# A change to a kernel

A Trainium2 kernel in raw Bass. Each change is traced through the code before it is run; then its result is given, and at the end why.

## The inputs

From the reference program:

~~~python
D_MODEL = 1024
BATCH = 1
SEQ = 512
DEPTH = 2
RMS_EPS = 1e-6
L2_EPS = 1e-6
CHUNK = 64
CONV_K = 4
GDN_HEADS = 4
GDN_DK = 128
GDN_DV = 128
HGRN_HEADS = 4
HGRN_DK = 128
HGRN_DV = 128
RET_HEADS = 4
RET_DK = D_MODEL // RET_HEADS
RET_DV = 2 * RET_DK
ROPE_BASE = 10000.0
N_GROUPS = 4
EXPERTS_PER_GROUP = 4
N_EXPERTS = N_GROUPS * EXPERTS_PER_GROUP
D_EXPERT = 256
TOP_K_INNER = 2
N_EVEN = (DEPTH + 1) // 2
N_ODD = DEPTH // 2
GDN_QK_W = GDN_HEADS * GDN_DK
GDN_V_W = GDN_HEADS * GDN_DV
GDN_CONV_W = 2 * GDN_QK_W + GDN_V_W
HGRN_K_W = HGRN_HEADS * HGRN_DK
HGRN_V_W = HGRN_HEADS * HGRN_DV
EVEN_SPLITS = (GDN_CONV_W, GDN_V_W, GDN_HEADS, GDN_HEADS, HGRN_K_W, HGRN_K_W, HGRN_V_W, HGRN_V_W)
EVEN_IN = sum(EVEN_SPLITS)
EVEN_MIX_W = GDN_V_W + HGRN_V_W
RET_QK_W = RET_HEADS * RET_DK
RET_V_W = RET_HEADS * RET_DV
ODD_SPLITS = (RET_QK_W, RET_QK_W, RET_V_W, RET_V_W)
ODD_IN = sum(ODD_SPLITS)
ODD_MIX_W = RET_V_W
kernel_name = 'hybrid_gdn_hgrn2_retnet_hmoe'
def setup_inputs(seed: int = 0) -> dict:
    key = jax.random.key(seed)
    ks = jax.random.split(key, 24)
    f32 = jnp.float32
    def normal(k, shape, scale):
        return scale * jax.random.normal(k, shape, f32)
    def gain(k, shape):
        return 1.0 + 0.02 * jax.random.normal(k, shape, f32)
    dt = jnp.exp(jax.random.uniform(ks[6], (N_EVEN, GDN_HEADS), f32, math.log(1e-3), math.log(1e-1)))
    return {
        'x': normal(ks[0], (BATCH, SEQ, D_MODEL), 1.0),
        'norm_mix_w': gain(ks[1], (DEPTH, D_MODEL)),
        'norm_ffn_w': gain(ks[2], (DEPTH, D_MODEL)),
        'even_w_in': normal(ks[3], (N_EVEN, D_MODEL, EVEN_IN), D_MODEL ** -0.5),
        'gdn_conv_w': normal(ks[4], (N_EVEN, CONV_K, GDN_CONV_W), CONV_K ** -0.5),
        'gdn_a_log': jnp.log(jax.random.uniform(ks[5], (N_EVEN, GDN_HEADS), f32, 1.0, 16.0)),
        'gdn_dt_bias': dt + jnp.log(-jnp.expm1(-dt)),
        'gdn_norm_w': gain(ks[7], (N_EVEN, GDN_DV)),
        'hgrn_lb_logits': normal(ks[8], (DEPTH + 1, HGRN_K_W), 0.1),
        'hgrn_norm_w': gain(ks[9], (N_EVEN, HGRN_DV)),
        'even_w_out': normal(ks[10], (N_EVEN, EVEN_MIX_W, D_MODEL), EVEN_MIX_W ** -0.5),
        'odd_w_in': normal(ks[11], (N_ODD, D_MODEL, ODD_IN), D_MODEL ** -0.5),
        'ret_norm_w': gain(ks[12], (N_ODD, RET_DV)),
        'odd_w_out': normal(ks[13], (N_ODD, ODD_MIX_W, D_MODEL), ODD_MIX_W ** -0.5),
        'router_c_w': normal(ks[14], (DEPTH, D_MODEL, N_GROUPS), D_MODEL ** -0.5),
        'router_c_b': normal(ks[15], (DEPTH, N_GROUPS), 0.01),
        'router_f_w': normal(ks[16], (DEPTH, D_MODEL, N_EXPERTS), D_MODEL ** -0.5),
        'router_f_b': normal(ks[17], (DEPTH, N_EXPERTS), 0.01),
        'moe_w_gate_up': normal(ks[18], (DEPTH, N_EXPERTS, D_MODEL, 2 * D_EXPERT), D_MODEL ** -0.5),
        'moe_w_down': normal(ks[19], (DEPTH, N_EXPERTS, D_EXPERT, D_MODEL), D_EXPERT ** -0.5),
        'final_norm_w': gain(ks[20], (D_MODEL,)),
    }
def setup_inputs(seed=0):
    import zlib
    import numpy as np
    out = dict(_drawn_inputs(seed))
    spreads = {}
    factors = {'hgrn_lb_logits': 8.0,
     'ret_norm_w': 4.38,
     'router_c_b': 4.778,
     'router_f_b': 4.415,
     'final_norm_w': 2.957}
    for name, (base, spread) in spreads.items():
        noise = np.random.default_rng([zlib.crc32(name.encode()), seed]).standard_normal(out[name].shape)
        drawn = base * np.exp(spread * noise) if base else spread * noise
        out[name] = jnp.asarray(drawn.astype(out[name].dtype))
    for name, factor in factors.items():
        out[name] = (out[name] * factor).astype(out[name].dtype)
    return out
~~~

## The kernel

This version passes the check below. Parts that the changes do not touch are left out, as marked.

~~~python
from contextlib import ExitStack
import concourse.bass as bass
from concourse import mybir
import numpy as np
F32 = mybir.dt.float32
F32R = mybir.dt.float32r
I32 = mybir.dt.int32
I8 = mybir.dt.int8
BF16 = mybir.dt.bfloat16
U32 = mybir.dt.uint32
ALU = mybir.AluOpType
ACT = mybir.ActivationFunctionType
AX = mybir.AxisListType
P = 128
SEQ = 512
DM = 1024
NT = SEQ // P
KD = DM // P
NH = 4
# ... lines 20 to 24 left out
NE = 16
NG = 4
EPG = 4
# ... lines 28 to 33 left out
SLOT_TILES = NE + 7
EMPTY = 4096.0
LEVELS = (1, 2, 4, 8, 16, 32)
DVE_LO = range(26, 36)
# ... lines 38 to 47 left out
MOE_PIECE = (4 * 10, 4 * 26 + 6 * NE)
# ... lines 49 to 65 left out
def dve_splits_at(step):
    k = step[0]
    if k == "part" and step[1] == 7:
        at = splits_at(step) if step[3][0] > 0 else {0: [first_piece(7) + 2], 1: [first_piece(7) + 3]}.get(step[2], [])
    elif k == "piece" or k == "part" and step[3][0] == 0:
        at = [first_piece(step[1]) + step[2] + 2]
    else:
        at = []
    return [i for i in at if i in DVE_LO]
def raw_slot(i):
    for m in MOE_PIECE:
# ... lines 77 to 88 left out
def rot_index(db):
    return [b for b, (_, w, _) in enumerate(BLOCKS) if isinstance(w, tuple) and w[0] in ("rq", "rk")].index(db)
def rotary(i):
    if any(m <= i < m + 6 * NE for m in MOE_PIECE):
        return False
    which = BLOCKS[i // 4 if i < MOE_PIECE[0] else (i - 6 * NE) // 4][1]
# ... lines 95 to 97 left out
    return "dve" if kind.endswith("out") or isinstance(which, tuple) and which[0] != "rg" else "act"
def evac_count(db, t):
    return 4 * sum(evac_engine(b) == evac_engine(db) for b in range(db)) + t + 1
# ... lines 101 to 107 stand in the diff
    return {0: (0,), 1: (1, 2), 3: (3, 4), 5: (5, 6)}.get(c, ())
def schedule():
    s = [("norm", 0)]
# ... lines 111 to 115 left out
    def part(db, kp, *ts):
        return ("part", db, kp, ts)
# ... lines 118 to 129 left out
    s += [part(4, 0, 2, 3), ("X", 0), ("X", 1), part(4, 1, 0, 1), ("M", 0), ("M", 1)]
# ... lines 131 to 236 left out
def build(nc, a, out):
    ctx = ExitStack()
    with ctx:
# ... lines 240 to 248 left out
        X = sb("x", [P, NT, DM])
        HTH = sb("hT_hi", [P, KD, SEQ], F32R)
        HTL = sb("hT_lo", [P, KD, SEQ], F32R)
# ... lines 252 to 256 left out
        small = sb("small", [P, 420])
        wba_h = sb("wba_hi", [P, KD, 8], F32R)
        wba_l = sb("wba_lo", [P, KD, 8], F32R)
        S = sb("state", [P, 512])
# ... lines 261 to 266 left out
        idx = sb("slot_rows", [P, 2, SLOT_TILES], I32)
        cur = sb("cur_rows", [P, 4], U32)
        eid = sb("overflow_expert", [1, 8], I32)
        ps = ctx.enter_context(nc.psum_tensor("ps", [P, 8, 512], F32))
        def reg(off, n):
            return ar[:, off:off + n]
        def rounded(off, n):
            return ar_r[:, off:off + n]
        def v3(ap, k):
            return ap.rearrange("p (k n) -> p k n", k=k)
        ss = small[:, 0:4]
        ms = small[:, 4:8]
        rs = small[:, 8:12]
        mhalf, phalf = small[:, 12:28], small[:, 28:44]
        onec = small[:, 412:413]
# ... lines 282 to 359 left out
        def hrow(T):
            return reg(4096 + 1024 * T if T < 2 else 9216 + 1024 * (T - 2), 1024)
        def wb(n):
            return ps[:, 0:2, :].rearrange("p b n -> p (b n)") if n == 0 else reg(6144, 1024)
# ... lines 364 to 376 left out
        def s_(name):
            if name not in SEM:
                SEM[name] = sem(name)
            return SEM[name]
# ... lines 381 to 460 left out
        class Line:
# ... lines 462 to 471 left out
            def read(self, ins, name):
                assert SIDE[SIDE_AT[name]][1] == self.who, name
                assert SIDE_READ[name] == self.reads + 1, (name, SIDE_READ[name], self.reads)
                self.reads += 1
# ... lines 476 to 481 stand in the diff
            pair = ap.rearrange("p x (b u) -> p x b u", u=2 * s)
            return pair[:, :, :, 0:s], pair[:, :, :, s:2 * s]
        def level_made(n, pr):
            return 2 * n + pr + 1
        def cols(T, w=P):
            return slice(T * w, T * w + w)
        def mm3(dst, lh, ll, rh, rl, first, last):
            nc.tensor.matmul(dst, lh, rh, start=first, stop=False)
# ... lines 490 to 499 left out
        RO = 12288
        def bf(off, n):
# ... lines 502 to 516 stand in the diff
        above = v3(reg(RO + 1064, 48), NE)
        ovc, ovx, onesrow = (reg(RO + 1112 + 18 * n, NE + 1) for n in range(3))
        ovt = reg(RO + 1166, NE)
        slotf = reg(RO + 1182, 8)
        slots_u, slotA, slotB = (reg(RO + n, 8).bitcast(U32) for n in (1190, 1198, 2554))
        rw = v3(reg(RO + 1206, 160), 8)
        iotas = reg(RO + 1366, 43 + SLOT_TILES + P)
# ... lines 524 to 530 stand in the diff
        hotB = v3(bf(RO + 1868, 8 * P), 8)
# ... lines 532 to 537 stand in the diff
        nw = reg(RO + 2554 + 8, KD)
        w12 = small[:, 404:412]
        def overflow_flag(eng, l):
# ... lines 541 to 558 left out
        def _(sp):
            def load_x(T):
                sp.dma_start(X[:, T, :], a["x"][0].rearrange("(T p) d -> T p d", p=P)[T]).then_inc(s_(f"x_loaded{T}"), 16)
# ... lines 562 to 604 left out
            after = MOE_PIECE[0] + 6 * NE
# ... lines 606 to 621 left out
        def _(pool):
            L = Line(pool, "pool")
            def lo(i):
                if i >= NPIECE or lo_by_dve(i):
                    return
                pool.wait_ge(hi_done, i + 1)
                wait_spl_free(pool, i)
                pool.tensor_tensor(columns_of(i, wl[:, i % NSPL, :, :]), raw_columns(i), columns_of(i, wh[:, i % NSPL, :, :]).bitcast(F32),
                                   ALU.subtract).then_inc(lo_pool, 1)
            def first_lo(n):
                if n == 0:
                    for i in range(3):
                        lo(i)
            def rsqrt(dst, src, n, ready, count, on):
                pool.wait_ge(ready, count)
                pool.tensor_tensor(dst, src, mhalf[:, 0:n], ALU.pow).then_inc(on, 1)
            def norm_scale(n, T):
                pool.wait_ge(s_("norm_ss"), 4 * n + T + 1)
                L(pool.tensor_scalar(ms[:, T:T + 1], ss[:, T:T + 1], EPS, None, ALU.add))
                pool.tensor_tensor(rs[:, T:T + 1], ms[:, T:T + 1], mhalf[:, 0:1], ALU.pow).then_inc(s_("norm_r"), 1)
            def carry():
                pool.tensor_tensor(gate_cell[:, :], mhalf[:, 0:1], mhalf[:, 0:1], ALU.add)
            def moe(l):
                m = MOE_PIECE[l]
                last_row = pool.to_reg(SEQ - 1)
                last_pair_row = pool.to_reg(2 * SEQ - 1)
                pool.wait_ge(s_("rows_known"), l + 1)
# ... lines 649 to 651 left out
                def gather(par):
                    pool.indirect_dma_start(out=xg[:, par, :], out_offset=None, in_=hs_dram[l],
                                            in_offset=bass.IndirectOffsetOnAxis(ap=idx[:, 0, par:par + 1].bitcast(U32), axis=0),
# ... lines 655 to 660 stand in the diff
                    col = it * 2 + (2 + par)
                    col = slice(col, col + 1) if isinstance(col, int) else bass.ds(col, 1)
                    pool.tensor_copy(cur[:, par:par + 1], idx[:, 0, col].bitcast(U32)).then_inc(G, 1)
# ... lines 664 to 667 left out
                def scatter(it, par, g):
                    col = it * 2 + par
                    col = slice(col, col + 1) if isinstance(col, int) else bass.ds(col, 1)
                    pool.tensor_copy(cur[:, 2 + par:3 + par], idx[:, 1, col].bitcast(U32)).then_inc(G, 1)
                    pool.wait_ge(G, g)
# ... lines 673 to 680 left out
                for par in range(2):
                    gather_ahead(0, par)
                    pool.wait_ge(G, 32 * l + par + 1)
                    gather_now(0, par)
                def two_experts(it):
                    for par in range(2):
                        gather_ahead(it + 1, par)
                        pool.wait_ge(G, it * 4 + (32 * l + 2 * par + 3))
# ... lines 689 to 731 left out
            for step in SCHEDULE:
                if step[0] in ("piece", "part", "rows"):
                    for i in splits_at(step):
                        lo(i)
# ... lines 736 to 739 left out
                elif step[0] == "outnorm":
                    lo(first_piece(step[2]) + 5)
# ... lines 742 to 749 left out
                elif step[0] == "onorm":
                    w, Ts = step[1:]
                    n = len(Ts)
                    rsqrt(ors[:, 4 * Ts[0]:4 * Ts[0] + 4 * n], oss[:, 4 * Ts[0]:4 * Ts[0] + 4 * n], 4 * n, s_("o_ms"),
                          onorm_count(w, Ts), s_("o_r"))
                elif step[0] == "evac" and BLOCKS[step[1]][1] and isinstance(BLOCKS[step[1]][1], tuple) and BLOCKS[step[1]][1][0] == "rg":
# ... lines 756 to 762 stand in the diff
            A = Line(act, "act")
            dense_reads = [0]
            def hi(i):
# ... lines 766 to 773 left out
            def consts():
                act.wait_ge(s_("consts_loaded"), 16 * 10)
                A(act.activation(wba_h[:, :, :], wba_raw, ACT.Copy), s_("consts_split"))
                act.wait_ge(s_("lb_args"), 1)
                A(act.activation(lbt[:, 0:12], lbt[:, 0:12], ACT.Exp), s_("consts_split"))
            def square(n, T):
                act.wait_ge(*x_ready(n, T))
                A(act.activation(squares(n), X[:, T, :], ACT.Square, scale=DM ** -0.5, accum_out=ss[:, T:T + 1]), s_("norm_ss"))
            def transposed(n, T):
                for g in range(2):
                    name = ("hT", n, T, g)
                    tile_is_ready(act, name)
                    A(act.activation(HTH[:, 4 * g:4 * g + 4, cols(T)], v3(tile(name), 4), ACT.Copy), s_("hT_hi_made"))
# ... lines 787 to 806 left out
            def outnorm(l, db):
                n = 2 * l + 1
                def store(T):
                    if T < NT - 1:
                        act.wait_ge(s_("h_ready"), h_count(n, T))
                    act.dma_start(hs_dram[l].rearrange("(T p) d -> T p d", p=P)[T], hrow(T)).then_inc(s_(f"h_stored{T // 2}"), 16)
# ... lines 813 to 823 left out
                act.wait_ge(s_("norm_w_applied"), 2 * l + 2)
                act.wait_ge(s_("norm_r"), 4 * n + NT)
# ... lines 826 to 828 left out
            def load_wb(n):
                act.dma_start(wb(n), NORM_W[n].rearrange("(a n) -> a n", a=1).broadcast_to([P, DM])).then_inc(s_("wb_loaded"), 16)
# ... lines 831 to 898 left out
            def evac(db, ts_=tuple(range(4))):
# ... lines 900 to 944 left out
                elif kind == "odd_in":
                    nm, h = which
                    if nm in ("rq", "rk"):
                        half_of = rq_half if nm == "rq" else rk_half
                        for hh in range(2):
                            for c in range(2):
                                act.wait_ge(s_("rot_full"), 4 * rot_index(db) + 2 * hh + c + 1)
                                A(act.activation(half_of(hh, c, 0), rot_temp(hh, c), ACT.Copy), s_("rot_hi"))
                    elif nm == "rv":
                        if h > 0:
                            tile_is_ready(act, ("ro", h - 1, NT - 1))
                        for t in range(4):
                            src = dense_tile(db, t)
                            A(act.activation(rv_half(t, 0), src, ACT.Copy), s_("rv_hi"))
                    else:
                        act.wait_ge(s_("rot_ready"), 4 * (h // 2) + 4)
                        for t in range(4):
# ... lines 962 to 965 left out
                            A(act.activation(gt[:, t % 2, :], src, ACT.Silu), rd)
            def ro(h):
                for T in range(NT):
                    name = ("ro", h, T)
                    tile_is_ready(act, name)
                    A(act.activation(Y1[:, T, h * RDV:(h + 1) * RDV], tile(name), ACT.Copy))
                    if T == 0 and h > 0:
                        act.wait_ge(s_("ro_r"), h)
# ... lines 974 to 983 stand in the diff
                    act.activation(sg[:, par, :], ps[:, par, 0:FE], ACT.Silu).then_inc(s_("silu_done"), 1)
                xT_hi(l, 0, 0)
                hi(m + 4)
# ... lines 987 to 1027 left out
                with act.If(n > 0):
                    with act.Fori(0, 7) as j:
# ... lines 1030 to 1033 left out
                        act.activation(sg[:, 0, :], ps[:, 0, 0:FE], ACT.Silu).then_inc(s_(f"ov_silu{l}"), 1)
# ... lines 1035 to 1049 left out
            for step in SCHEDULE:
# ... lines 1051 to 1081 left out
                elif k == "X":
# ... lines 1083 to 1099 left out
                elif k == "evac":
                    if step[1] in (8, 24):
# ... lines 1102 to 1104 left out
                        for dst, src in ((Lst, a["c_Lst"]), (iotas, a["c_iota"]),
                                         (bias[:, 0:4], a["router_c_b"][l].rearrange("(a n) -> a n", a=1).broadcast_to([P, 4])),
                                         (bias[:, 4:20], a["router_f_b"][l].rearrange("(a n) -> a n", a=1).broadcast_to([P, NE])),
# ... lines 1108 to 1114 stand in the diff
                        evac(step[1])
                elif k == "yT":
                    yT(*step[1:])
# ... lines 1118 to 1124 left out
                elif k == "moe":
                    hi(MOE_PIECE[step[1]] + 3)
                    moe(step[1])
        @block.vector
        def _(dve):
            D = Line(dve, "dve")
            tt, ts, stt = dve.tensor_tensor, dve.tensor_scalar, dve.scalar_tensor_tensor
            def consts():
# ... lines 1133 to 1139 left out
                D(tt(v3(lbt[:, 0:12], 3), v3(lb3, 3), bc_m(lbs[:, 0:4], 3), ALU.subtract), s_("lb_args"))
# ... lines 1141 to 1153 left out
            def norm(n):
# ... lines 1155 to 1162 left out
                for T in range(NT):
# ... lines 1164 to 1168 left out
                    dve.wait_ge(s_("norm_r"), 4 * n + T + 1)
# ... lines 1170 to 1176 left out
            def scaled(l, T):
                n = 2 * l + 1
                dve.wait_ge(s_("norm_r"), 4 * n + T + 1)
                D(stt(hrow(T), X[:, T, :], rs[:, T:T + 1], wb(n), ALU.mult, ALU.mult), s_("h_ready"))
            def outnorm(l, db):
                c0 = BLOCKS[db][2]
                def add(T):
                    dve.wait_ge(dense_ready, 4 * db + T + 1)
                    x = X[:, T, c0:c0 + 512]
# ... lines 1186 to 1188 left out
                D(tt(rw, rw, nw.unsqueeze(2).broadcast_to([P, KD, 20]), ALU.mult), s_("norm_w_applied"))
                D(dve.tensor_copy(Lst_b, Lst))
                D(dve.memset(ones_b, 1.0))
                D(dve.memset(onesrow, 1.0))
                D(dve.memset(ovc[:, 0:1], 0.0))
                D(dve.memset(any80[:, 64:80], 0.0))
# ... lines 1195 to 1197 left out
                add(1)
                dve.wait_ge(s_("wb_loaded"), 16 * (2 * l + 1))
                scaled(l, 0)
# ... lines 1201 to 1211 stand in the diff
                    dve.wait_ge(s_("hT_hi_made"), hT_hi_count(nm))
                    hi, lo = (x[:, 4 * g:4 * g + 4, cols(T)] for x in ((HTH2, HTL2) if name[0:3] == ("yT", 1, 0) else (HTH, HTL)))
                    if name[0:2] == ("yT", 0):
                        D.read(stt(lo, v3(tile(nm), 4), head_w[:, g:g + 1], hi.bitcast(F32), ALU.mult, ALU.subtract), nm)
                    else:
                        D.read(tt(lo, v3(tile(nm), 4), hi.bitcast(F32), ALU.subtract), nm)
            def gate_inputs():
                tile_is_ready(dve, "ba_tok")
                t = v3(tile("ba_tok")[:, 0:64], 8)
                for n in range(2):
                    D(tt(v3(zsp, 8)[half(n), :, :], t[half(n), :, 4 + 2 * n:6 + 2 * n], bc_m(dtb[half(n), 2 * n:2 * n + 2], 8), ALU.add))
                D(dve.tensor_copy(v3(beta, 8)[half(0), :, :], t[half(0), :, 0:2]))
                D.read(dve.tensor_copy(v3(beta, 8)[half(1), :, :], t[half(1), :, 2:4]), "ba_tok")
                D(ts(spt, zsp, -1.0, None, ALU.mult))
                D(tt(esp, zsp, spt, ALU.max), s_("z_ready"))
            def bc_b(ap, n=CH):
                return ap.unsqueeze(2).broadcast_to([P, ap.shape[1], n])
            def of(g, n=8):
                return slice(n * g, n * g + n)
            def q_sums():
                tile_is_ready(dve, "nq")
                D.read(ts(qss, tile("nq")[:, 0:16], EPS, None, ALU.add), "nq")
                D(dve.reciprocal(rq2, qss), s_("qk_sums"))
            def k_sums():
                tile_is_ready(dve, "nk")
                D.read(ts(kss, tile("nk")[:, 0:16], EPS, None, ALU.add), "nk")
# ... lines 1238 to 1317 left out
            def oscale(w, Ts):
                dve.wait_ge(s_("o_r"), onorm_count(w, Ts))
# ... lines 1320 to 1328 left out
            def of_pair(ap, pr):
# ... lines 1330 to 1365 left out
            def lo(i):
                dve.wait_ge(hi_done, i + 1)
                wait_spl_free(dve, i)
                tt(wl[:, i % NSPL, :, :], raw_at(i), wh[:, i % NSPL, :, :].bitcast(F32), ALU.subtract).then_inc(lo_dve, 1)
            def dense_read_by_act(db, t):
                dve.wait_ge(dense_read["act"], evac_count(db, t))
            def evac(db, ts_=tuple(range(4))):
# ... lines 1373 to 1418 left out
                elif kind == "odd_in" and which[0] == "rv":
                    for t in range(4):
                        dve.wait_ge(s_("rv_hi"), 4 * which[1] + t + 1)
                        D(tt(rv_half(t, 1), ps[:, t, :], rv_half(t, 0).bitcast(F32), ALU.subtract), dense_read["dve"])
                elif kind == "odd_in" and which[0] == "rg":
                    h = which[1]
                    dve.wait_ge(s_("ro_r"), h + 1)
                    for t in range(4):
                        dense_read_by_act(db, t)
                        y = Y1[:, t, h * RDV:(h + 1) * RDV]
                        D(stt(y, y, ors[:, t:t + 1], gt[:, t % 2, :], ALU.mult, ALU.mult))
                        D(tt(y, y, rnw, ALU.mult), s_("g_used"))
                elif kind.endswith("out"):
                    for t in range(4):
                        dve.wait_ge(dense_ready, 4 * db + t + 1)
                        x = X[:, t, c0:c0 + 512]
                        D(tt(x, x, ps[:, t, :], ALU.add), dense_read["dve"])
            def score(h):
# ... lines 1437 to 1439 left out
                for J in range(NT):
# ... lines 1441 to 1443 left out
                    D(tt(hi, sc, DH[:, 0:n], ALU.mult))
                    D(tt(t, sc, DH[:, 0:n], ALU.mult))
                    D.read(tt(rat_half(J, 1), t, hi.bitcast(F32), ALU.subtract), ("sc", h, J))
# ... lines 1447 to 1497 stand in the diff
                D(tt(slotv, slotv, over, ALU.add))
                D(tt(sl8, oh, slotv.unsqueeze(2).broadcast_to([P, 4, 2, NE]), ALU.mult))
                D(dve.tensor_reduce(slotf, sl8.rearrange("p T j e -> p (T j) e"), AX.X, ALU.add))
                D(dve.tensor_copy(slots_u, slotf))
            def overflow_hot():
                n7 = SLOT_TILES - NE
# ... lines 1504 to 1511 stand in the diff
            def overflow_rows(l):
                dve.wait_ge(s_("r_rows"), 2 * l + 2)
                slot_rows(over_at, slice(NE, SLOT_TILES), None)
                D(tt(v3(cmp7, 7), bc_m(ovx[:, 1:NE + 1], 7), iota8[:, 0:7].unsqueeze(2).broadcast_to([P, 7, 16]), ALU.is_le))
                D(dve.tensor_reduce(eidf[:, 0:7], v3(cmp7, 7), AX.X, ALU.add))
                D(ts(eidf[:, 0:7], eidf[:, 0:7], float(NE - 1), None, ALU.min))
                D(dve.tensor_copy(eidf[:, 7:8], ovx[:, NE:NE + 1]))
                D(dve.tensor_copy(eid[:, :], eidf[0:1, :]), s_("slots_known"))
            def pair_weights(l):
                dve.wait_ge(s_("r_exp"), 2 * l + 2)
                D(dve.tensor_reduce(gp, r_a, AX.X, ALU.add))
                D(ts(mx, ed, 1.0, None, ALU.add))
                D(tt(gp, gp, mx, ALU.mult))
                w = v3(w12, 4)
                D(dve.reciprocal(w[:, :, 0], gp))
                D(tt(w[:, :, 1], w[:, :, 0], ed, ALU.mult))
            def xT_lo(l, e, par):
                for g in range(2):
                    dve.wait_ge(s_("xT_hi"), e * 2 + (32 * l + g + 1))
                    tt(HTL[:, 2 * par + g, :], ps[:, 4 + g, :], HTH[:, 2 * par + g, :].bitcast(F32), ALU.subtract).then_inc(s_("xT_lo"), 1)
            def moe(l):
                m = MOE_PIECE[l]
                route(l)
                def lo_in(n, it=0):
                    dve.wait_ge(hi_done, it * 12 + (n + 1))
                    tt(wl[:, n % NSPL, :, :], raw_at(in_turn(n, it)), wh[:, n % NSPL, :, :].bitcast(F32),
                       ALU.subtract).then_inc(lo_dve, 1)
                def gated(E, par):
# ... lines 1540 to 1547 stand in the diff
                lo_in(m + 5)
                xT_lo(l, 1, 1)
                lo_in(m + 6)
# ... lines 1551 to 1553 left out
                def expert(it, par):
# ... lines 1555 to 1558 left out
                    tt(HTL[:, 4 + par, 0:256], ps[:, 6, 0:256], HTH[:, 4 + par, 0:256].bitcast(F32), ALU.subtract)\
                        .then_inc(s_("aT_lo"), 1)
                    if not last or par == 0:
                        for j in (3, 4, 5, 6):
                            lo_in(b + j, it)
# ... lines 1564 to 1566 left out
                        lo_in(b + 7, it)
                        if not last:
                            lo_in(b + 8, it)
# ... lines 1570 to 1582 left out
            dve.memset(onec, 1.0).then_inc(s_("one_row_set"), 1)
# ... lines 1584 to 1651 left out
        def _(pe):
            mm = nc.tensor.matmul
# ... lines 1654 to 1687 left out
            def rawT(l, half, T):
                pe.wait_ge(dense_read["dve"], evac_count((8, 24)[l] + half, T))
                t = open_tile(("xT", l, half, T))
                for j in range(4):
                    c = 512 * half + P * j
                    ins = tr(t[:, cols(j)], X[:, T, c:c + P], ident[:, :])
                done(ins)
            def outnorm(l, db):
# ... lines 1696 to 1709 left out
                def logits(T, halves_of_row=(0, 1)):
                    for hf in halves_of_row:
                        if hf == 1:
# ... lines 1713 to 1719 stand in the diff
                rawT(l, 1, 0)
                finish(2)
                tile_is_read(pe, ("xT", l, 0, NT - 1))
                pe.wait_ge(s_("norm_w_applied"), 2 * l + 1)
                logits(0)
                rawT(l, 1, 1)
                finish(3, (2,))
# ... lines 1727 to 1736 stand in the diff
                        pe.wait_ge(s_("z_used"), 4 + T + 1)
                    else:
                        pe.wait_ge(s_("g_used"), 4 * (2 * kh + 1) + T + 1)
# ... lines 1740 to 1752 left out
            def ba_by_token():
                tile_is_read(pe, "ba")
                t = open_tile("ba_tok")
                for c in range(NC):
                    for n in range(2):
                        ins = mm(t[half(n), 8 * c:8 * c + 8], baT[:, CH * c:CH * c + CH], ident[0:8, 0:8], start=True, stop=True)
# ... lines 1759 to 1779 left out
            def piece(db, kp, part=tuple(range(NT))):
# ... lines 1781 to 1788 left out
                for t in part:
# ... lines 1790 to 1792 left out
                    for k2 in range(2):
                        k = 2 * kp + k2
                        first, last = kp == 0 and k2 == 0, kp == 3 and k2 == 1
# ... lines 1796 to 1887 left out
                tile_is_read(pe, ("X", g))
# ... lines 1889 to 2012 left out
            def ro(h):
                b = [b for b, x in enumerate(BLOCKS) if x[1] == ("rv", h)][0]
# ... lines 2015 to 2029 left out
            def warm(n):
                for _ in range(n):
                    mm(ps[:, 3, :], HTH[:, 7, 0:P], HTH[:, 6, :], start=True, stop=True)
            def slots_to_rows(dst, token, nobody, hot):
                mm(dst, ones_b, nobody, start=True, stop=False)
                for n in range(8):
                    if n % 4 == 0:
                        pe.wait_ge(s_("r_hot"), hot + n // 4 + 1)
                    ins = mm(dst, hotB[:, n, :], token[:, n, :], start=False, stop=n == 7)
                return ins
            def moe(l):
# ... lines 2041 to 2057 stand in the diff
                    return n % NSPL
                def gate_up(par, j, n, it=0):
                    sl = split_ready(n, it)
# ... lines 2061 to 2068 left out
                warm(4)
# ... lines 2070 to 2077 left out
                pe.wait_ge(s_("r_hot"), 4 * l + 4)
                slots_to_rows(over_at, hotO, empty[:, 2 * NE - SLOT_TILES:SLOT_TILES], 4 * l + 2).then_inc(s_("r_rows"), 1)
# ... lines 2080 to 2207 left out
def shape_constants():
    i = np.arange(P)
    same = i[:, None] // CH == i[None, :] // CH
    c = {"c_ident": np.eye(P), "c_U": same & (i[:, None] <= i[None, :])}
    row, col = i[:, None] % CH, np.arange(CH)[None, :]
    b16 = row // 16 == col // 16
    c["c_gm"] = np.stack([row <= col, b16 & (row < col), ~b16 & (row < col), row > col, row == col], 1)
    c["c_Lst"] = i[:, None] < i[None, :]
# ... lines 2216 to 2222 stand in the diff
    f = np.float32
    inv = f(1.0) / (f(10000.0) ** np.linspace(0.0, 1.0, RDK // 2, dtype=f))
    ang = (np.arange(SEQ, dtype=f)[None, :] * inv.astype(f)[:, None]).astype(f).astype(np.float64)
    c["c_cos"], c["c_sin"] = np.cos(ang), np.sin(ang)
    lg = np.log(1.0 - 2.0 ** (-5.0 - np.arange(NH)))
    rel = np.arange(SEQ)[None, :] - i[:, None]
    c["c_decay"] = np.where(rel >= 0, np.exp(np.maximum(rel, 0) * lg[:, None, None]), 0.0) * RDK ** -0.5
    c = {k: np.ascontiguousarray(v, dtype=np.float32) for k, v in c.items()}
    j, i = np.arange(CH // 2)[None, :], i[:, None] % CH
    lv = [(i // (2 * s) == j // s) & (i % (2 * s) < s) for s in LEVELS]
    c["c_lv"] = np.ascontiguousarray(np.stack(lv, 1), dtype=np.float32)
# ... lines 2234 to 2237 left out
def kernel(**inputs):
# ... lines 2239 to 2242 left out
    for name, v in [(n, inputs[n]) for n in _INS] + sorted(shape_constants().items()):
        v = np.ascontiguousarray(v)
# ... lines 2245 to 2250 left out
~~~

## The check

Each version is built for the chip and then run in the instruction-level simulator with its race detector on. The run must end, and the outputs must be finite and agree with the reference within bounds. A version can fail by a data race, a semaphore race, a deadlock, NaN or inf, wrong values, a read of memory that it has not written, or a refusal by the build. The simulator fills memory that was never written with NaN and refuses most reads of bytes that still belong to an earlier tile.

## Change 1, to the kernel above

~~~diff
--- before.py
+++ after.py
@@ -101,7 +101,7 @@
 def h_count(n, T):
     return sum(NT - (m in (1, 3)) for m in range(n)) + T + 1
 def lo_by_dve(i):
-    return i in DVE_LO or any(m + 2 <= i < m + 6 * NE for m in MOE_PIECE)
+    return i in DVE_LO or any(m + 4 <= i < m + 6 * NE for m in MOE_PIECE)
 def lo_count(i):
     return sum(lo_by_dve(j) == lo_by_dve(i) for j in range(i + 1)) + 4 * lo_by_dve(i)
 def states_of(c):
@@ -476,6 +476,8 @@
                 self(ins, tile_read[self.who])
         def bc_h(ap, n=P):
             return ap.unsqueeze(2).broadcast_to([ap.shape[0], 4, n])
+        def bc_h8(ap):
+            return ap.unsqueeze(2).broadcast_to([P, 8, 4])
         def bc_m(ap, n=4):
             return ap.unsqueeze(1).broadcast_to([ap.shape[0], n, ap.shape[1]])
         def halves(ap, s):
@@ -502,15 +504,14 @@
             return reg(off, n // 2).bitcast(BF16)
         Lst = reg(RO, 128)
         Lst_b, ones_b = bf(RO + 128, 128), bf(RO + 192, 128)
-        lg = v3(reg(RO + 256, 80), 4)
+        logit = v3(reg(RO + 256, 80), 2)
         bias = reg(RO + 336, 20)
         any80 = bf(RO + 356, 80)
         cd = v3(reg(RO + 400, 16), 4)
-        ckey = v3(reg(RO + 416, 16), 4)
-        other = v3(reg(RO + 432, 16), 4)
         r_a = v3(reg(RO + 448, 16), 4)
-        mx, kmax, gp, ed, m1, m2 = (reg(RO + 464 + 4 * n, 4) for n in range(6))
-        fm, fd, fkey = (v3(reg(RO + 488 + 64 * n, 64), 4) for n in range(3))
+        mx, gp, ed = (reg(RO + 464 + 4 * n, 4) for n in range(3))
+        top = v3(reg(RO + 476, 8), 4)
+        ahead, rank, ranked = reg(RO + 2576, 160), reg(RO + 2736, 80), reg(RO + 2816, 64)
         oh = reg(RO + 680, 128).rearrange("p (T j e) -> p T j e", T=4, j=2)
         sl8 = reg(RO + 808, 128).rearrange("p (T j e) -> p T j e", T=4, j=2)
         over, slotv = (v3(reg(RO + 936 + 64 * n, 64), 4) for n in range(2))
@@ -524,7 +525,7 @@
         iota8, offs16, limits, past16 = iotas[:, 0:8], iotas[:, 8:24], iotas[:, 24:27], iotas[:, 27:43]
         iotaA, iotaB = iotas[:, 43:43 + SLOT_TILES], iotas[:, 43 + SLOT_TILES:43 + SLOT_TILES + P]
         tokv = reg(RO + 1560, 16)
-        first = reg(RO + 1576, NE)
+        beaten_by = reg(RO + 1576, NE)
         hitA = v3(bf(RO + 1592, 8 * (SLOT_TILES - NE)), 8)
         hotA = v3(bf(RO + 1684, 16 * NE), 8)
         hotO = v3(bf(RO + 1812, 16 * (SLOT_TILES - NE)), 8)
@@ -532,6 +533,7 @@
         empty = bf(RO + 2500, 2 * NE)
         logits_at = ps[:, 0:2, 0:40].rearrange("p b (t c) -> p t b c", t=2)
         rows_at, over_at = ps[:, 2, 0:2 * NE], ps[:, 7, P:P + 2 * (SLOT_TILES - NE)]
+        place_at = ps[:, 2, 64:144]
         rowf = reg(RO + 2530, SLOT_TILES)
         eidf = reg(RO + 2380, 8)
         cmp7 = reg(RO + 2388, 112)
@@ -655,6 +657,8 @@
                                             bounds_check=last_row, oob_is_err=False).then_inc(s_(f"xg_loaded{par}"), 16)
                 gather(0)
                 gather(1)
+                lo(m + 2)
+                lo(m + 3)
                 G = s_("pool_moe")
                 def gather_ahead(it, par):
                     pool.wait_ge(s_("xT_ready"), it * 4 + (32 * l + 2 * par + 2))
@@ -756,7 +760,6 @@
                     h = BLOCKS[step[1]][1][1]
                     rsqrt(ors[:, 0:4], oss[:, 0:4], 4, s_("ro_ms"), h + 1, s_("ro_r"))
                 elif step[0] == "moe":
-                    lo(MOE_PIECE[step[1]] + 3)
                     moe(step[1])
         @block.scalar
         def _(act):
@@ -974,10 +977,11 @@
                     A.read(act.activation(tile(name), tile(name), ACT.Square, accum_out=oss[:, T:T + 1]), name)
             def moe(l):
                 m = MOE_PIECE[l]
-                act.wait_ge(s_("r_cexp"), l + 1)
+                act.wait_ge(s_("r_cexp"), 2 * l + 2)
                 A(act.activation(r_a, cd, ACT.Exp), s_("r_exp"))
                 act.wait_ge(s_("r_eexp"), l + 1)
                 A(act.activation(ed, ed, ACT.Exp), s_("r_exp"))
+                A(act.activation(small[:, 414:415], onec, ACT.Silu))
                 used = s_("moe_used")
                 def silu(E, par, count):
                     act.wait_ge(used, count)
@@ -1108,7 +1112,7 @@
                                          (rw[:, :, 0:4], a["router_c_w"][l].rearrange("(k p) c -> p k c", p=P)),
                                          (rw[:, :, 4:20], a["router_f_w"][l].rearrange("(k p) c -> p k c", p=P)),
                                          (nw, a["norm_ffn_w"][l].rearrange("(k p) -> p k", p=P)),
-                                         (tokv, a["c_tok"]), (first, a["c_first"])):
+                                         (tokv, a["c_tok"]), (beaten_by, a["c_beat"])):
                             with nc.allow_non_contiguous_dma(reason="one value of a norm weight per partition and block"):
                                 act.dma_start(dst, src).then_inc(s_("router_loaded"), 16)
                     if not BLOCKS[step[1]][0].endswith("out"):
@@ -1201,11 +1205,13 @@
                 add(2)
                 scaled(l, 1)
                 scaled(l, 2)
+                ranks(l, 0)
                 add(3)
+                D(tt(hrow(NT - 1), X[:, NT - 1, :], wb(2 * l + 1), ALU.mult), s_("norm_w_applied"))
                 name = ("xT", l, 1, NT - 1)
                 tile_is_ready(dve, name)
                 D.read(dve.tensor_copy(hTf[:, 4:8, cols(NT - 1)], v3(tile(name), 4)), name)
-                D(tt(hrow(NT - 1), X[:, NT - 1, :], wb(2 * l + 1), ALU.mult), s_("norm_w_applied"))
+                slots(l, 0)
             def lo_tiles(name, T):
                 for g in range(2):
                     nm = name + (g,)
@@ -1447,51 +1453,58 @@
             def ro(h):
                 tile_is_read(dve, ("ro", h, NT - 1))
                 D(ts(oss[:, 0:4], oss[:, 0:4], 1.0 / RDV, EPS, ALU.mult, ALU.add), s_("ro_ms"))
+            def ranks(l, G):
+                Ts = slice(2 * G, 2 * G + 2)
+                dve.wait_ge(s_("norm_r"), 4 * (2 * l + 1) + 2 * G + 2)
+                dve.wait_ge(s_("r_logits"), 2 * l + G + 1)
+                half_lg, half_rank = logit[:, G, :], rank[:, 40 * G:40 * G + 40]
+                raw_lg = sl8[:, Ts, :, :].rearrange("p T j e -> p T (j e)")[:, :, 0:20]
+                D(tt(raw_lg, logits_at[:, G, :, :], rs[:, Ts].unsqueeze(2).broadcast_to([P, 2, 20]), ALU.mult))
+                D(tt(v3(half_lg[:, 0:8], 2), raw_lg[:, :, 0:4], bc_m(bias[:, 0:4], 2), ALU.add))
+                D(tt(v3(half_lg[:, 8:40], 2), raw_lg[:, :, 4:20], bc_m(bias[:, 4:20], 2), ALU.add))
+                of4 = v3(half_lg, 10)
+                D(tt(ahead.rearrange("p (g i j) -> p g i j", i=4, j=4), of4.unsqueeze(2).broadcast_to([P, 10, 4, 4]),
+                     of4.unsqueeze(3).broadcast_to([P, 10, 4, 4]), ALU.subtract))
+                D(tt(v3(ahead, 10), v3(ahead, 10), bc_m(beaten_by, 10), ALU.is_gt))
+                D(dve.tensor_reduce(half_rank, v3(ahead, 40), AX.X, ALU.add))
+                among = v3(ranked, 4)[:, Ts, :]
+                D(stt(v3(ranked[:, 32 * G:32 * G + 32], 8), bc_h8(half_rank[:, 0:8]), 8.0, v3(half_rank[:, 8:40], 8), ALU.mult, ALU.add))
+                D(ts(any80[:, 32 * G:32 * G + 32], ranked[:, 32 * G:32 * G + 32], 1.0, None, ALU.is_le), s_("r_any"))
+                D(tt(oh[:, Ts, :, :], among.unsqueeze(2).broadcast_to([P, 2, 2, NE]),
+                     iota8[:, 0:2].unsqueeze(1).unsqueeze(3).broadcast_to([P, 2, 2, NE]), ALU.is_equal))
+            def slots(l, G):
+                Ts, n = slice(2 * G, 2 * G + 2), slice(4 * G, 4 * G + 4)
+                dve.wait_ge(s_("r_pos"), 2 * l + G + 1)
+                at = v3(place_at[:, 0:64], 4)[:, Ts, :]
+                D(tt(sl8[:, Ts, :, :], oh[:, Ts, :, :], at.unsqueeze(2).broadcast_to([P, 2, 2, NE]), ALU.mult))
+                D(dve.tensor_reduce(slotf[:, n], sl8[:, Ts, :, :].rearrange("p T j e -> p (T j) e"), AX.X, ALU.add))
+                D(tt(hotA[:, n, :].rearrange("p n (j e) -> p n j e", j=2),
+                     oh[:, Ts, :, :].rearrange("p T j e -> p (T j) e").unsqueeze(2).broadcast_to([P, 4, 2, NE]),
+                     tokv.rearrange("p (j n) -> p n j", j=2)[:, n, :].unsqueeze(3).broadcast_to([P, 4, 2, NE]), ALU.mult))
+                D(tt(hotB[:, n, :], iotaB.unsqueeze(1).broadcast_to([P, 4, P]), slotf[:, n].unsqueeze(2).broadcast_to([P, 4, P]), ALU.is_equal),
+                  s_("r_hot"))
             def route(l):
-                dve.wait_ge(s_("norm_r"), 4 * (2 * l + 1) + NT)
-                dve.wait_ge(s_("r_logits"), l + 1)
-                by_bank = lg.rearrange("p (t b) c -> p t b c", b=2)
-                D(tt(by_bank, logits_at, rs.rearrange("p (t b) -> p t b", b=2).unsqueeze(3).broadcast_to([P, 2, 2, 20]), ALU.mult))
-                D(tt(lg, lg, bc_m(bias), ALU.add))
-                c, f = lg[:, :, 0:4], lg[:, :, 4:20]
-                D(dve.tensor_reduce(mx, c, AX.X, ALU.max))
-                D(tt(cd, c, bc_h(mx, 4), ALU.subtract), s_("r_cexp"))
-                D(stt(ckey, cd, 0.0, bc_m(first[:, NE - 4:NE]), ALU.is_equal, ALU.mult))
-                D(dve.tensor_reduce(kmax, ckey, AX.X, ALU.max))
-                D(tt(other, ckey, bc_h(kmax, 4), ALU.is_lt))
-                D(stt(fm.rearrange("p T (g e) -> p T g e", g=4), other.unsqueeze(3).broadcast_to([P, 4, 4, 4]), -1e30,
-                      f.rearrange("p T (g e) -> p T g e", g=4), ALU.mult, ALU.add))
-                for j, m in enumerate((m1, m2)):
-                    D(dve.tensor_reduce(m, fm, AX.X, ALU.max))
-                    D(tt(fd, fm, bc_h(m, NE), ALU.subtract))
-                    D(stt(fkey, fd, 0.0, bc_m(first), ALU.is_equal, ALU.mult))
-                    D(dve.tensor_reduce(kmax, fkey, AX.X, ALU.max))
-                    D(tt(oh[:, :, j, :], fkey, bc_h(kmax, NE), ALU.is_equal))
-                    if j == 0:
-                        D(stt(fm, oh[:, :, 0, :], -2e30, fm, ALU.mult, ALU.add))
-                D(tt(v3(any80[:, 0:64], 4), oh[:, :, 0, :], oh[:, :, 1, :], ALU.add), s_("r_any"))
-                D(tt(ed, m2, m1, ALU.subtract), s_("r_eexp"))
-                for j in range(2):
-                    c, of_pair = slice(NE * j, NE * (j + 1)), tokv[:, 8 * j:8 * j + 8]
-                    D(tt(hotA[:, :, c], oh.rearrange("p T j e -> p (T j) e"), of_pair.unsqueeze(2).broadcast_to([P, 8, NE]), ALU.mult))
-                dve.wait_ge(s_("r_pos"), l + 1)
-                at, count = v3(ps[:, 7, 0:64], 4), ps[:, 7, 64:80]
-                D(tt(sl8, oh, at.unsqueeze(2).broadcast_to([P, 4, 2, NE]), ALU.mult))
-                D(dve.tensor_reduce(slotf, sl8.rearrange("p T j e -> p (T j) e"), AX.X, ALU.add))
-                for n in (0, 4):
-                    D(tt(hotB[:, n:n + 4, :], iotaB.unsqueeze(1).broadcast_to([P, 4, P]),
-                         slotf[:, n:n + 4].unsqueeze(2).broadcast_to([P, 4, P]), ALU.is_equal), s_("r_hot"))
+                ranks(l, 1)
+                slots(l, 1)
+                dve.wait_ge(s_("r_rows"), 2 * l + 1)
+                slot_rows(rows_at, slice(0, NE), s_("rows_known"))
+                for G in range(2):
+                    Ts, c = slice(2 * G, 2 * G + 2), v3(logit[:, G, 0:8], 2)
+                    D(dve.tensor_reduce(mx[:, Ts], c, AX.X, ALU.max))
+                    D(tt(cd[:, Ts, :], c, mx[:, Ts].unsqueeze(2).broadcast_to([P, 2, 4]), ALU.subtract), s_("r_cexp"))
+                    D(tt(sl8[:, Ts, :, :], oh[:, Ts, :, :], v3(logit[:, G, 8:40], 2).unsqueeze(2).broadcast_to([P, 2, 2, NE]), ALU.mult))
+                D(dve.tensor_reduce(top, sl8, AX.X, ALU.add))
+                D(tt(ed, top[:, :, 1], top[:, :, 0], ALU.subtract), s_("r_eexp"))
+                count = place_at[:, 64:80]
                 D(tt(above, count.unsqueeze(2).broadcast_to([P, NE, 3]), limits.unsqueeze(1).broadcast_to([P, NE, 3]), ALU.is_gt))
                 D(dve.tensor_reduce(ovc[:, 1:NE + 1], above, AX.X, ALU.add))
                 D(dve.tensor_tensor_scan(ovx, onesrow, ovc, 0.0, ALU.mult, ALU.add))
-                dve.wait_ge(s_("r_rows"), 2 * l + 1)
-                slot_rows(rows_at, slice(0, NE), s_("rows_known"))
             def slot_rows(found, c, on):
                 D(dve.tensor_reduce(rowf[:, c], v3(found, 2).rearrange("p j n -> p n j"), AX.X, ALU.add))
                 D(dve.tensor_copy(idx[:, 1, c], rowf[:, c]))
                 D(ts(idx[:, 0, c], idx[:, 1, c], 1, None, ALU.logical_shift_right), on)
             def overflow_slots(l):
-                at = v3(ps[:, 7, 0:64], 4)
+                at = v3(place_at[:, 0:64], 4)
                 D(stt(ovt, ovx[:, 0:NE], 128.0, past16, ALU.mult, ALU.add))
                 D(stt(over, at, 128.0, bc_m(ovt), ALU.is_ge, ALU.mult))
                 D(tt(slotv, at, bc_m(offs16), ALU.add))
@@ -1504,8 +1517,8 @@
                 D(ts(slotB, slots_u, P - 1, None, ALU.bitwise_and))
                 D(ts(slotA, slots_u, 7, None, ALU.logical_shift_right))
                 D(tt(hitA, iotaA[:, NE:SLOT_TILES].unsqueeze(1).broadcast_to([P, 8, n7]), slotA.unsqueeze(2).broadcast_to([P, 8, n7]), ALU.is_equal))
-                for j in range(2):
-                    D(tt(hotO[:, :, n7 * j:n7 * (j + 1)], hitA, tokv[:, 8 * j:8 * j + 8].unsqueeze(2).broadcast_to([P, 8, n7]), ALU.mult))
+                D(tt(hotO.rearrange("p n (j e) -> p n j e", j=2), hitA.unsqueeze(2).broadcast_to([P, 8, 2, n7]),
+                     tokv.rearrange("p (j n) -> p n j", j=2).unsqueeze(3).broadcast_to([P, 8, 2, n7]), ALU.mult))
                 for n in (0, 4):
                     D(tt(hotB[:, n:n + 4, :], iotaB.unsqueeze(1).broadcast_to([P, 4, P]),
                          slotB[:, n:n + 4].unsqueeze(2).broadcast_to([P, 4, P]), ALU.is_equal), s_("r_hot"))
@@ -1540,8 +1553,6 @@
                     dve.wait_ge(s_("silu_done"), E + 1)
                     tt(aact[:, par, :], sg[:, par, :], ps[:, par, FE:2 * FE], ALU.mult).then_inc(s_("act_done"), 1)
                 overflow_slots(l)
-                lo_in(m + 2)
-                lo_in(m + 3)
                 overflow_hot()
                 xT_lo(l, 0, 0)
                 lo_in(m + 4)
@@ -1713,7 +1724,7 @@
                             tile_is_read(pe, ("xT", l, 1, T))
                         for k in range(4 * hf, 4 * hf + 4):
                             ins = mm(logits_at[:, T // 2, T % 2, :], hTf[:, k, cols(T)], rw[:, k, :], start=k == 0, stop=k == KD - 1)
-                    if T == NT - 1 and halves_of_row[-1] == 1:
+                    if T in (1, NT - 1) and halves_of_row[-1] == 1:
                         ins.then_inc(s_("r_logits"), 1)
                 finish(0)
                 finish(1)
@@ -1727,10 +1738,22 @@
                 logits(1)
                 rawT(l, 1, 2)
                 finish(3, (3,))
+                places(l, 0)
                 logits(3, (0,))
+                rawT(l, 1, 3)
                 logits(2)
-                rawT(l, 1, 3)
                 logits(3, (1,))
+            def places(l, G):
+                c = slice(32 * G, 32 + 48 * G)
+                pe.wait_ge(s_("r_any"), 2 * l + G + 1)
+                mm(place_at[:, c], Lst_b, any80[:, c], start=True, stop=False)
+                for T in range(2 * G + 1 + G):
+                    first = max(2 * G, T + 1)
+                    after = slice(NE * first, c.stop)
+                    n = (c.stop - NE * first) // NE
+                    held = any80[:, NE * T:NE * T + NE].unsqueeze(1).broadcast_to([P, n, NE])
+                    ins = mm(v3(place_at[:, after], n), ones_b, held, start=False, stop=T == 2 * G + G)
+                ins.then_inc(s_("r_pos"), 1)
             def yT(l, kh, Ts):
                 for T in Ts:
                     if l == 0:
@@ -2041,17 +2064,12 @@
                 m = MOE_PIECE[l]
                 for t in range(4):
                     tile_is_read(pe, SIDE[SIDE_AT[("xT", l, 1, NT - 1)] - t][0])
-                pe.wait_ge(s_("r_any"), l + 1)
-                mm(ps[:, 7, 0:80], Lst_b, any80, start=True, stop=False)
-                for T in range(NT):
-                    held = any80[:, NE * T:NE * T + NE].unsqueeze(1).broadcast_to([P, NT - T, NE])
-                    ins = mm(v3(ps[:, 7, NE * (T + 1):80], NT - T), ones_b, held, start=False, stop=T == NT - 1)
-                ins.then_inc(s_("r_pos"), 1)
+                places(l, 1)
                 slots_to_rows(rows_at, hotA, empty, 4 * l).then_inc(s_("r_rows"), 1)
-                warm(14)
+                warm(10)
                 def split_ready(n, it):
                     pe.wait_ge(hi_done, it * 12 + (n + 1))
-                    if n < m + 2:
+                    if n < m + 4:
                         pe.wait_ge(lo_pool, lo_count(n))
                     else:
                         pe.wait_ge(lo_dve, it * 12 + lo_count(n))
@@ -2216,7 +2234,8 @@
     T, j = np.arange(NT), np.arange(2)
     pair_row, tile_row = 2 * i[:, None, None] + 0 * T[None, :, None] + j, 2 * P * T[None, :, None] - EMPTY + 0 * (i[:, None, None] + j)
     c["c_tok"] = np.concatenate([pair_row.reshape(P, 8), tile_row.reshape(P, 8)], 1)
-    c["c_first"] = np.broadcast_to(np.arange(NE, 0, -1), (P, NE))
+    j = np.arange(EPG)
+    c["c_beat"] = np.broadcast_to(np.where(j[None, :] < j[:, None], -np.finfo(np.float32).tiny, 0.0).reshape(-1), (P, NE))
     e = np.arange(NE)
     row = np.concatenate([np.arange(8), P * e, P * np.arange(1, 4), P * (NE - 1 - e), np.arange(SLOT_TILES), i])
     c["c_iota"] = np.broadcast_to(row, (P, row.size))
~~~

### Trace

1. Hunks in order.
- `lo_by_dve`: pieces m+2, m+3 move from DVE to Pool; `lo_count` shifts.
- `bc_h8` added.
- SBUF names: `logit` [2,40], `top` RO+476, `ahead` RO+2576..2735, `rank` ..2815, `ranked` ..2879; `first` becomes `beaten_by`.
- `place_at = ps[:, 2, 64:144]`: bank 2, formerly bank 7.
- Pool: `lo(m+2)`, `lo(m+3)` after the gathers; `lo(MOE_PIECE+3)` removed.
- ACT: `r_cexp` wait 2l+2; dummy Silu into `small[:, 414:415]`; `c_beat` load.
- DVE `outnorm`: `ranks(l,0)`, `slots(l,0)`; `hrow(3)` multiply moved earlier.
- DVE `ranks`, `slots`, new `route`; `overflow_slots` reads `place_at`; `hotO` in one op; two `lo_in` removed.
- PE: `r_logits` twice per layer; `places(l,0)` in `outnorm`, `places(l,1)` in `moe`; `warm(10)`; `split_ready` threshold m+4.
- Constant `c_beat`.

2. Semaphore counts, l=0 then l=1.
- `r_logits`: T=1 gives 1, `logits(3,(1,))` gives 2; `logits(3,(0,))` has `halves_of_row[-1] == 0`. Waits 2l+G+1 = 1, 2, 3, 4.
- `r_any`, `r_pos`: one increment per G, waits 1, 2, 3, 4.
- `r_cexp`: two per layer, ACT waits 2, 4.
- `r_hot`: `slots` ×2 plus `overflow_hot` ×2 = 4 per layer, matching `4 * l + 4`.
- `norm_r` for G=0, l=0: 4+2 = 6, tiles 0 and 1.
All agree.

3. Lo pieces. Pool formerly called `lo(m+3)`, which returned at once because `lo_by_dve` was true. Now `lo(m+2)`, `lo(m+3)` increment `lo_pool`; PE waits `lo_count(n)` for n < m+4. With m=40, `lo_count(44)` = 10+1+4 = 15, formerly `lo_count(42)` = 15: the first DVE increment in `moe` keeps its number. Pool waits `hi_done` 43, 44; ACT issues `hi(m+3)` before `moe`. `wait_spl_free` is left out. The removed `lo_in` waits on `hi_done` guarded only those pieces.

4. Is there a cycle in `outnorm`? `ranks(0,0)` needs `r_logits` 1, from `logits(1)`, before `places`. PE then runs `rawT(l,1,2)` (needs `add(2)`, earlier), `finish(3,(3,))`, and waits `r_any`. DVE then `add(3)` (needs finish(3)), waits on tile ("xT",l,1,3), which PE makes after `places`. `slots(l,0)` waits `r_pos` 1, already issued. Tile opening order ("xT" 1,2 then 1,3) is unchanged. No cycle on the printed lines.

5. Bank 0/1 `logits_at`. DVE reads both banks at G=0 in the first op of `ranks`; PE's next writes there, `logits(3,(0,))`, follow the `r_any` wait, which a later DVE op raises. The region `[:, t, b, :]`: T=3 is bank 1 columns 20:40, T=2 is bank 0 columns 20:40. So `logits(2)` with `start=True` clears bank 0 only, and T=3's open group in bank 1 survives. G=0 reads T=0 (b=0), T=1 (b=1), matching `rs[:, 0:2]`.

6. Bank 2 as `place_at`. It is dense tile t=2; `add(2)` reads it on DVE before `ranks(l,0)`, and `places(l,0)` waits `r_any`, so the overwrite is ordered. `slots(l,0)` reads after `r_pos` 1; `places(l,1)` waits `r_any` 2, raised later on DVE. `slots_to_rows(rows_at...)` writes bank 2 columns 0:32: does it collide with `slots(l,1)` reading `place_at`?
- PE order: `places(l,1)` raises `r_pos` 2, then immediately `mm(dst, ones_b, nobody, start=True, stop=False)` into `ps[:, 2, 0:32]` with no wait.
- Then n=0 waits `r_hot` ≥ 4l+1, which `slots(l,0)` already raised in `outnorm`. So matmuls n=0..3 also issue without stalling.
- DVE in `slots(l,1)`: waits `r_pos` 2, then `tt(sl8, oh, at...)` reads `ps[:, 2, 96:128]`.
- Nothing orders those five PE writes to bank 2 against that DVE read of bank 2, all 128 partitions. Only n=4 waits `r_hot` 2, raised after the read.
In the passing code the positions sat in bank 7 and `rows_at` in bank 2, different banks. The Trainium skill, page "PSUM — Partial Sum Buffer", states that a TensorE write and a VectorE read in one bank × quadrant collide even at disjoint columns, and must be semaphore-guarded by bank. The PE instructions follow `r_pos` directly and the DVE read starts on the same increment, so they are unordered on every schedule: a PSUM bank conflict, first met in layer 0's `moe`.

7. Values in bank 2. `places(0)`: c = 0:32; loop range(1): T=0, first=1, after 16:32, n=1. `places(1)`: c = 32:80; range(4): T=0,1 give first=2, n=3; T=2 first=3, n=2; T=3 first=4, n=1, stop at T==3. `start=True` clears bits, not data, so columns 64:96 keep G=0's positions for `overflow_slots`. `any80[:, 64:80]` is memset 0. `count` and `overflow_slots` reads come after `r_rows` 2l+1. Later bank 2 writers in `moe` are left out; `warm` uses bank 3.

8. Ranks. `ahead[g,i,j] = x[j] - x[i]`; `is_gt` against `beat[i,j]` = -tiny for j<i, else 0: the count of entries ahead, ties to the lower index; i=j gives 0 > 0 false. `half_lg` holds 2 coarse groups then 8 fine groups; `half_rank[:, 0:8]` is (T,g), fine is (T,g,e) as v3(…,8): `ranked` = 8·coarse rank + fine rank; values 0 and 1 select the top two in the best group. `oh[j]` = equals `iota8[j]`; `iotas` is loaded with the router constants, before the `rw` multiply. `top[:, :, j]` sums the selected logits; `ed` = second − first. `raw_lg` in `sl8[:, Ts]` is 32 wide per T, 20 used, consumed before `slots` overwrites. The arithmetic matches the old routing.

9. Operands. `stt` here takes 3-D patterns; the `tt` ops are at most 4-D; one PSUM input each. `hotA` (j e) layout equals the former `c = slice(NE*j, ...)`, with `tokv[j*8+n]`. `small` has 420 columns; `onec` is memset by DVE early, and ACT has waited on later DVE semaphores. `beaten_by` keeps the DMA count.

10. SBUF RO+2576..2879 = 14864..15167. `nw` ends at RO+2570. The size of `ar` and other tenants of those words during `outnorm` are left out. Routing writes now happen earlier, during `outnorm`, into `oh`, `sl8`, `hotA`, `hotB`; `any80`, `rw` already lived in that region then. Readers of the previous layer's `hotB` finished long before. The `hrow(3)` move leaves `norm_w_applied` at two per layer; ACT's wait 2l+2 is met earlier, and its lines 826-828 are left out.

11. Weighing. Counts, deadlock and values close. The one fault visible on printed lines is step 6: unordered PE writes to `rows_at` and the DVE read of `place_at` in bank 2, present on every schedule, met in layer 0. Out-of-range or overlapping `ahead` rests on unseen lines. The forecast is a data race, provided the detector tracks PSUM by bank rather than by byte.

Verdict before the run: it fails with a data race (chance of passing: 22 in 100).

### Result

The version failed with a data race.

~~~text
PsumBankConflict: PSUM bank conflict (core 0): DVE READ(ps) and the earlier PE WRITE(ps) both use PSUM bank 2, partitions 0-31, and nothing orders them: the earlier instruction is PE instruction #2308 and engine DVE is only synchronized with PE instructions through #2303.
Prior Instruction I-8578 :  PE Matmult out=[dt.float32@ps_set+1024:[[4096, 128], [1, 32]]] in=[dt.bfloat16@arena_set+28040:[[45056, 128], [1, 32]], dt.bfloat16@arena_set+28696:[[45056, 128], [1, 128]]] start_tensor_calc=False stop_tensor_calc=False tile_size=(128, 128) tile_position=(0, 0) 
Current Instruction I-4439 : DVE TensorTensor wait:S[r_pos]>=2 out=[dt.float32@arena_set+13160:[[22528, 128], [1, 64]]] in=[dt.float32@arena_set+13032:[[22528, 128], [1, 64]], dt.float32@ps_set+1120:[[4096, 128], [16, 2], [0, 2], [1, 16]]] op=AluOpType.mult  update:S[dve_line]++1
~~~

## Trying a fix

Step 6 found this. PE #2308 is the `n=3` matmul into `rows_at` (`ps_set+1024`), DVE I-4439 reads `place_at` (`ps_set+1120`) in `slots(l, 1)`, and #2303 raised `r_pos`. PE needs `r_hot` 4l+2 before `rows_at` opens; the `over_at` call already waits for 4l+4.

~~~diff
--- before.py
+++ after.py
@@ -2066,4 +2066,5 @@
                     tile_is_read(pe, SIDE[SIDE_AT[("xT", l, 1, NT - 1)] - t][0])
                 places(l, 1)
+                pe.wait_ge(s_("r_hot"), 4 * l + 2)
                 slots_to_rows(rows_at, hotA, empty, 4 * l).then_inc(s_("r_rows"), 1)
                 warm(10)
~~~

`r_hot` reaches 4l+2 only after `slots(l, 1)` has read `place_at` and built `hotB`, so all nine matmuls into bank 2 follow that read. DVE needs only `r_pos` to get there, so no cycle arises, and no count changes. The arena row of 22528 words holds `ahead`, `rank` and `ranked`. Left-out tenants of those words, or later writers of bank 2 in `moe`, could still show a second fault; passing is likelier. Chance of passing: 71 in 100.

The patched version passed the check.

The pass confirms the order: `r_hot` 4l+2 follows the `place_at` read in DVE's order, so the patch cures the fault; it was not run on a chip. All of the change stays. Given up is the overlap of the first five `rows_at` matmuls with `slots(l, 1)`, including its building of `hotB`, which no bank rule asks for. A semaphore raised by the read of `place_at` itself would order less; it was not tried. The forecast's risks rested on left-out lines.

## Why change 1 failed

The rule that decides goes by bank × quadrant: the Trainium skill, "PSUM — Partial Sum Buffer", states that a TensorE write and a VectorE read there collide even at disjoint columns, with status 1004 and mostly wrong read data. A chip would be exposed to the same harm (not run). In the earlier kernel the positions sat in bank 7, away from `rows_at`, and the layer's first `r_hot` increment came after their read.

The trace in hindsight. The forecast was right, and step 6 decided it; its finding holds. Steps 3, 7 (later bank 2 writers) and 10 rested on left-out lines, and the tile order in step 4 on unseen `finish` and `open_tile`. The message settles that for this PE write and DVE read the detector goes by PSUM bank and partitions 0-31, not by byte. The patched version keeps `ahead`, `rank`, `ranked`, the lo pieces and both regions of bank 2, so its pass answers those doubts in the simulator only.

To carry over. When a change moves a PSUM region into another bank, list every other region of that bank and check each access by PE, DVE or ACT against each access by another of these engines in the same 32-partition quadrant, disjoint columns included. When a producer is split in two halves, check whether a consumer's wait is now met by the earlier half and no longer orders it after the later half's reads.
